# A change to a kernel

A Trainium2 kernel in raw Bass. Each change is traced through the code before it is run; then its result is given, and at the end why.

## The inputs

From the reference program:

~~~python
D_MODEL = 1024
BATCH = 1
SEQ = 1024
DEPTH = 1
DEC_BATCH = 8
DEC_SEQ = 8
PAST_LEN = 1024
PAGE_SIZE = 128
HEAD_DIM = 64
NSA_HEADS = 8
NSA_KV_HEADS = 2
NSA_GROUP = NSA_HEADS // NSA_KV_HEADS
NSA_W = NSA_HEADS * HEAD_DIM
NSA_KV_W = NSA_KV_HEADS * HEAD_DIM
CMP_LEN = 32
CMP_STRIDE = 16
CMP_HID = 128
SLC_BLOCK = 64
SLC_TOPK = 16
WINDOW = 512
RET_HEADS = 4
RET_W = RET_HEADS * HEAD_DIM
RET_CHUNK = 64
MEM_HEADS = 4
MEM_W = MEM_HEADS * HEAD_DIM
N_MEM = 256
MIX_W = NSA_W + RET_W + MEM_W
IN_SIZES = (NSA_W, 2 * NSA_KV_W, 2 * NSA_KV_W, 2 * NSA_KV_W, 3 * NSA_HEADS, NSA_W, RET_W, RET_W, RET_W, RET_W, MEM_W, MEM_W)
IN_W = 2 * NSA_W + 6 * NSA_KV_W + 3 * NSA_HEADS + 4 * RET_W + 2 * MEM_W
Q_BLOCK = 128
ROPE_BASE = 10000.0
EPS = 1e-6
NEG_INF = -1e30
SCALE = HEAD_DIM ** -0.5
kernel_name = 'hymba_nsa_retention_decoder_step'
_drawn_inputs = setup_inputs
def setup_inputs(seed: int = 0) -> dict:
    key = jax.random.key(seed)
    ks = jax.random.split(key, 24)
    f32 = jnp.float32
    nrm = lambda k, s, sc: jax.random.normal(k, s, f32) * sc
    n_pages = PAST_LEN // PAGE_SIZE
    n_used = DEC_BATCH * n_pages
    n_pool = n_used + n_used // 4
    wb = min(WINDOW, PAST_LEN)
    page_table = jax.random.permutation(ks[8], n_pool)[:n_used].reshape(DEC_BATCH, n_pages).astype(jnp.int32)
    return {
        'x_prompt': nrm(ks[0], (BATCH, SEQ, D_MODEL), 1.0),
        'mem_prompt': nrm(ks[1], (BATCH, N_MEM, D_MODEL), 1.0),
        'x_sample': nrm(ks[2], (DEC_BATCH, DEC_SEQ, D_MODEL), 1.0),
        'cache_nsa_cmp': nrm(ks[3], (DEPTH, n_pool, PAGE_SIZE, 2, NSA_KV_HEADS, HEAD_DIM), 1.0),
        'cache_nsa_slc': nrm(ks[4], (DEPTH, n_pool, PAGE_SIZE, 2, NSA_KV_HEADS, HEAD_DIM), 1.0),
        'cache_nsa_win': nrm(ks[5], (DEPTH, DEC_BATCH, wb, 2, NSA_KV_HEADS, HEAD_DIM), 1.0),
        'state_ret': nrm(ks[6], (DEPTH, DEC_BATCH, RET_HEADS, HEAD_DIM, HEAD_DIM), 1.0),
        'cache_mem': nrm(ks[7], (DEPTH, DEC_BATCH, N_MEM, 2, MEM_HEADS, HEAD_DIM), 1.0),
        'page_table': page_table,
        'ln_mix': 1.0 + nrm(ks[9], (DEPTH, D_MODEL), 0.05),
        'w_in': nrm(ks[10], (DEPTH, D_MODEL, IN_W), D_MODEL ** -0.5),
        'cmp_pe': nrm(ks[11], (DEPTH, 2, CMP_LEN, HEAD_DIM), 0.1),
        'cmp_w1': nrm(ks[12], (DEPTH, 2, CMP_LEN * HEAD_DIM, CMP_HID), (CMP_LEN * HEAD_DIM) ** -0.5),
        'cmp_b1': nrm(ks[13], (DEPTH, 2, CMP_HID), 0.02),
        'cmp_w2': nrm(ks[14], (DEPTH, 2, CMP_HID, HEAD_DIM), CMP_HID ** -0.5),
        'ret_gn': 1.0 + nrm(ks[15], (DEPTH, RET_W), 0.05),
        'ln_mem': 1.0 + nrm(ks[16], (DEPTH, D_MODEL), 0.05),
        'w_mem_kv': nrm(ks[17], (DEPTH, D_MODEL, 2 * MEM_W), D_MODEL ** -0.5),
        'w_out': nrm(ks[18], (DEPTH, MIX_W, D_MODEL), MIX_W ** -0.5),
        'ln_final': 1.0 + nrm(ks[19], (D_MODEL,), 0.05),
    }
def setup_inputs(seed=0):
    import zlib
    import numpy as np
    out = dict(_drawn_inputs(seed))
    spreads = {}
    factors = {'cache_nsa_cmp': 2.764,
     'cache_nsa_slc': 4.878,
     'cmp_pe': 5.637,
     'cmp_b1': 8.0,
     'ret_gn': 4.299,
     'cache_mem': 3.24}
    for name, (base, spread) in spreads.items():
        noise = np.random.default_rng([zlib.crc32(name.encode()), seed]).standard_normal(out[name].shape)
        drawn = base * np.exp(spread * noise) if base else spread * noise
        out[name] = jnp.asarray(drawn.astype(out[name].dtype))
    for name, factor in factors.items():
        out[name] = (out[name] * factor).astype(out[name].dtype)
    return out
~~~

## The kernel

This version passes the check below. Parts that the changes do not touch are left out, as marked.

~~~python
import numpy as np
import concourse.bass as bass
from concourse import mybir
F32 = mybir.dt.float32
F32R = mybir.dt.float32r
BF16 = mybir.dt.bfloat16
I32 = mybir.dt.int32
ALU = mybir.AluOpType
ACT = mybir.ActivationFunctionType
AX = mybir.AxisListType
D = 1024
T = 1024
NDB, DS = 8, 8
NS_TOK = NDB * DS
PAST, PAGE, NPOOL = 1024, 128, 80
NPG = PAST // PAGE
HD = 64
QT = T // 128
NT = QT + 1
NM = 256
WIN = 512
INW = 3352
KT = D // 128
SCALE = HD ** -0.5
EPS = 1e-6
NEG = -1e30
C_QN, C_KVC, C_KVS, C_KVW, C_G, C_ZN, C_QR, C_ZR, C_QM, C_ZM = 0, 512, 768, 1024, 1280, 1304, 1816, 2584, 2840, 3096
CHUNKS = [(0, 512), (512, 512), (1024, 280), (1304, 512), (1816, 512), (2328, 512), (2840, 512), (0, 512)]
# ... lines 29 to 73 left out
M_CAUSAL, M_TAIL, M_CMP, M_NEW, M_WINH = 0, 128, 256, 256 + 64 * QT, 256 + 64 * QT + 256
M_W = M_WINH + 8
class Region:
    def __init__(self, nc, at, tag):
        self.nc, self.at, self.tag = nc, at, tag
    def __call__(self, name, shape, dt=F32):
# ... lines 80 to 83 left out
class Link:
    def __init__(self, eng, sem):
        self.eng, self.sem, self.n = eng, sem, 0
    def do(self, ins):
        self.n += 1
        ins.then_inc(self.sem, 1)
    def wait(self):
        self.eng.wait_ge(self.sem, self.n)
    def step(self, ins):
        self.do(ins)
        self.wait()
def build(nc, io, stop="D"):
# ... lines 96 to 99 left out
    sem = {}
    def S(name):
        if name not in sem:
            sem[name] = nc.alloc_semaphore(name)
        return sem[name]
    hD = nc.dram_tensor("h_scratch", [T + NS_TOK, INW], F32, kind="Internal").ap()
# ... lines 106 to 119 left out
    ident = fix("ident", [128, 128])
    identb = fix("identb", [128, 128], BF16)
    colc = fix("colc", [128, 18])
    KCs = fix("KCs", [128, NDB, 64])
    VC = fix("VC", [64, NDB + 1, 128])
    KCp = fix("KCp", [128, 2, 64], F32R)
# ... lines 126 to 134 left out
    HST = 3
# ... lines 136 to 140 left out
    psum = nc.alloc_psum_tensor("psum", [128, 8 * 512], F32)
    bank = lambda b, n=512: psum[:, 512 * b:512 * b + n]
# ... lines 143 to 173 left out
    rp = Region(nc, arena, "p_")
    maskb = rp("maskb", [128, M_W], BF16)
    KS = rp("KS", [128, 2, 2, T], F32R)
    V = rp("V", [128, 2, QT, 128])
    KM = rp("KM", [128, 4, NM], F32R)
    VM = rp("VM", [128, 2, 256])
    split_at = rp.at
    QA = [rp(f"QA{i}", [128, 12, 128], F32R) for i in range(2)]
    QB = [rp(f"QB{i}", [128, 12, 128], F32R) for i in range(2)]
    rk = Region(nc, split_at, "pk_")
    Ktok = rk("Ktok", [128, 2, QT, 128])
    Kmt = rk("Kmt", [128, 2, 256])
    mraw = rk("mraw", [128, M_W])
    assert rk.at <= rp.at
    qd = [rp(f"qd{i}", [128, 12, 2, HD]) for i in range(2)]
# ... lines 189 to 203 stand in the diff
    SG = [ru(f"SG{i}", [128, 2, NPG, 256]) for i in range(2)]
    WG = [ru(f"WG{i}", [128, 2, 4, 256]) for i in range(2)]
    rm = Region(nc, s_at, "m_")
    MK = [rm(f"MK{i}", [128, 4, 2, 512]) for i in range(2)]
    KTm = rm("KTm", [128, 4, 2, NM])
    QM = rm("QM", [128, 2, NDB, 128])
    assert rm.at <= ru.at
    KTs = ru("KTs", [128, 2, PAST])
    KTw = ru("KTw", [128, 2, WIN])
    KTn = ru("KTn", [128, 2, NS_TOK])
    QP = ru("QP", [128, NDB, 128])
    PC = ru("PC", [128, 64])
    PW = ru("PW", [128, WIN + 64])
# ... lines 217 to 259 left out
    def split_w_hi(act, j):
        for half in range(2):
# ... lines 262 to 265 left out
            nc.scalar.copy(whi[j % 2][:, 4 * half:4 * half + 4, 0:w_n[j]], wraw[m % 2][:, :, 0:w_n[j]]).then_inc(S("w_hi"), 1)
    def split_w_lo(dve, j):
        for half in range(2):
# ... lines 269 to 271 left out
            nc.vector.tensor_tensor(wlo[j % 2][:, ks, 0:w_n[j]], wraw[m % 2][:, :, 0:w_n[j]],
                                    whi[j % 2][:, ks, 0:w_n[j]].bitcast(F32), ALU.subtract).then_inc(S("w_split"), 1)
# ... lines 274 to 308 left out
    def pool_compress(pool):
# ... lines 310 to 315 left out
        for u in range(NITEM):
            r = irows(u)
            pool.wait_ge(S("g_in"), 16 * (2 * NPG * (u + 1) if u < NDB // 2 else NDB * NPG + 1))
# ... lines 319 to 323 left out
    def pe_compress(pe):
# ... lines 325 to 327 left out
        nc.tensor.transpose(bank(7, 32), pe_raw[:], ident[0:32, 0:32]).then_inc(S("c_pe"), 1)
# ... lines 329 to 335 left out
        def tr(idx):
# ... lines 337 to 339 left out
            for g in range(4):
                if idx >= 1:
                    pe.wait_ge(S("c_lo"), 4 * (idx - 1) + g + 1)
                for j in range(4):
                    kk, kv = 2 * g + j // 2, j % 2
                    l = nc.tensor.transpose(bank(g)[:, 128 * j:128 * j + r], G2[0:r, v, kv, 2 * kk:2 * kk + 2, :], ident[0:r, 0:r])
                l.then_inc(S("c_tr"), 1)
        def hidden(idx):
# ... lines 348 to 357 left out
            for l in range(2):
                for kk in range(8):
                    first, last = l == 0 and kk == 0, l == 1 and kk == 7
# ... lines 361 to 365 left out
        def second(idx):
# ... lines 367 to 371 left out
            nb = 2 if u < NDB // 2 else 1
# ... lines 373 to 395 left out
    def act_compress(act):
        act.wait_ge(S("c_w1"), 32)
        for i in range(4):
            nc.scalar.copy(w1hi[:, i // 2, i % 2], w1raw[:, i // 2, i % 2]).then_inc(S("c_w1hi"), 1)
        def hi(idx):
            if idx >= 2:
                act.wait_ge(S("c_mm"), idx - 1)
            for g in range(4):
                act.wait_ge(S("c_tr"), 4 * idx + g + 1)
                dst, src = ct_views(idx, g, cthi)
                nc.scalar.copy(dst, src).then_inc(S("c_hi"), 1)
        def gelu(idx):
# ... lines 408 to 411 left out
            nc.scalar.activation(hid[idx % 2][:, 0:n, 0:63], bank(4 + idx % 2, 64 * n).rearrange("p (g c) -> p g c", c=64)[:, :, 0:63],
                                 ACT.Gelu_apprx_tanh, bias=small[:, 64 + idx % 2:65 + idx % 2]).then_inc(S("c_gelu"), 1)
# ... lines 414 to 421 left out
        for kv in range(2):
            rows = slice(64 * kv, 64 * kv + 64)
            nc.scalar.copy(KCp[rows, kv, :], psum[rows, 512 * 6:512 * 6 + 64]).then_inc(S("c_kcp_hi"), 1)
    def dve_compress(dve):
# ... lines 426 to 433 left out
        def lo(idx):
            for g in range(4):
                dve.wait_ge(S("c_hi"), 4 * idx + g + 1)
                dst, src = ct_views(idx, g, ctlo)
                hv, _ = ct_views(idx, g, cthi)
# ... lines 439 to 460 left out
        for kv in range(2):
            rows, other = slice(64 * kv, 64 * kv + 64), slice(64 - 64 * kv, 128 - 64 * kv)
            nc.vector.tensor_tensor(KCp[other, kv, :], psum[rows, 512 * 6:512 * 6 + 64], KCp[rows, kv, :].bitcast(F32), ALU.subtract).then_inc(S("c_kv"), 1)
    N_CKV = NIDX - 1 + 2
    def sp_retention(sp):
        sp.wait_ge(S("c_kv"), N_CKV)
        sp.dma_start(retc[:], io["c_ret"]).then_inc(S("r_const"), 16)
        sp.dma_start(gnb[:], io["ret_gn"].to_broadcast([128, 256])).then_inc(S("r_const"), 16)
# ... lines 469 to 481 left out
        sp.wait_ge(S("r_bd"), QT)
# ... lines 483 to 490 left out
    def pool_retention(pool):
        ch = Link(pool, S("r_pool"))
# ... lines 493 to 495 left out
        for n in range(NT):
# ... lines 497 to 510 left out
            pool.tensor_tensor(o[:, :, 1], rtmp[0:r, 2], rtmp[0:r, 3], ALU.add).then_inc(S("r_rope"), 1)
# ... lines 512 to 520 left out
    def pe_retention(pe):
# ... lines 522 to 540 left out
        def output(n):
# ... lines 542 to 566 left out
            else:
                l.then_inc(S("r_out"), 1)
                pe.wait_ge(S("r_qz"), 2)
                pe.wait_ge(S("r_kvr"), QT)
# ... lines 571 to 584 left out
    def act_retention(act):
        for n in range(NT):
# ... lines 587 to 590 left out
            nc.scalar.copy(RT[n % 2][:, :, 0:r], bank(0).rearrange("p (i c) -> p i c", i=4)[:, :, 0:r]).then_inc(S("r_rt"), 1)
        act.wait_ge(S("r_ve"), 1)
        nc.scalar.activation(small[:, 116:152], small[:, 80:116], ACT.Sqrt).then_inc(S("r_sd"), 1)
    def dve_retention(dve):
        ch = Link(dve, S("r_dve"))
# ... lines 596 to 610 left out
        def norm(n):
# ... lines 612 to 618 left out
            nc.vector.tensor_tensor(oc, o, mu.rearrange("p (h o) -> p h o", o=1).to_broadcast([r, 4, HD]), ALU.subtract).then_inc(S("r_o"), 1)
# ... lines 620 to 624 left out
        for n in range(NT):
            norm(n)
            dve.wait_ge(S("r_use"), n + 1)
            if n < QT:
# ... lines 629 to 635 left out
                nc.vector.tensor_scalar(BD[:, 1], kvt[:, 1], colc[:, 1:2], None, ALU.mult).then_inc(S("r_bd"), 1)
# ... lines 637 to 651 left out
        nc.vector.tensor_scalar(v, v, 1.0 / HD, EPS, ALU.mult, ALU.add).then_inc(S("r_ve"), 1)
        dve.wait_ge(S("r_sd"), 1)
        ch.step(nc.vector.reciprocal(rs, sd))
        rsqrt_polish(dve, ch, rs, v, small[:, 0:36])
        for n in range(NT):
            r = tile_rows(n)
            oc = OC[0:r, n].rearrange("p (h e) -> p h e", h=4)
            ch.step(nc.vector.tensor_tensor(oc, oc, rs[0:r, 4 * n:4 * n + 4].rearrange("p (h o) -> p h o", o=1).to_broadcast([r, 4, HD]), ALU.mult))
            nc.vector.tensor_tensor(OC[0:r, n], OC[0:r, n], gnb[0:r], ALU.mult).then_inc(S("r_done"), 1)
    def rsqrt_polish(dve, ch, y, v, tmp):
        ch.step(nc.vector.tensor_tensor(tmp, y, y, ALU.mult))
# ... lines 663 to 709 stand in the diff
    p_chunks, p_steps = prompt_schedule()
    def chunk_act(c):
        return p_chunks[c][0] == "p" and c % 2 == 0
    def chunks_before(c, test):
        return sum(test(k) for k in range(c))
    def wait_chunk_read(eng, c):
        if chunk_act(c):
            eng.wait_ge(S("pt_act"), chunks_before(c + 1, chunk_act))
        else:
            eng.wait_ge(S("pt_dve"), c + 1 - chunks_before(c + 1, chunk_act))
    p_index = [k for k, c in enumerate(p_chunks) if c[0] == "p"]
    p_rank = {c: n for n, c in enumerate(p_index)}
    last_chunk = {p_chunks[c][1]: c for c in p_index}
# ... lines 723 to 734 stand in the diff
        sp.dma_start(mraw[:], io["c_mask"]).then_inc(S("p_const"), 16)
        for br, c in enumerate((C_KVS, C_KVW)):
            sp.dma_start(Ktok[:, br], hD[0:T, c:c + 128].rearrange("(t p) n -> p t n", p=128)).then_inc(S("p_const"), 16)
            sp.dma_start(V[:, br], hD[0:T, c + 128:c + 256].rearrange("(t p) n -> p t n", p=128)).then_inc(S("p_const"), 16)
        sp.dma_start(Kmt[:], new_mem[:, 0:256].rearrange("(t p) n -> p t n", p=128)).then_inc(S("p_const"), 16)
        sp.dma_start(VM[:], new_mem[:, 256:512].rearrange("(t p) n -> p t n", p=128)).then_inc(S("p_const"), 16)
        for i in range(QT):
            rows = slice(128 * i, 128 * i + 128)
            if i >= 2:
                sp.wait_ge(S("p_tr"), q_last[i - 2] + 1)
            for j in range(2):
# ... lines 746 to 752 stand in the diff
                sp.dma_start(zt[i % 2][:, o:o + n], hD[rows, c:c + n]).then_inc(S(f"p_z{i % 2}"), 16)
    def pe_prompt(pe):
        pe.wait_ge(S("r_done"), NT)
        pe.wait_ge(S("p_const"), 16 * 7)
        for br in range(2):
            for half in range(2):
                for j in range(4):
                    l = nc.tensor.transpose(bank(2 * br + half)[:, 128 * j:128 * j + 128], Ktok[:, br, 4 * half + j, :], ident[:])
                l.then_inc(S("p_ktr"), 1)
        for pr in range(2):
            for mt in range(2):
                l = nc.tensor.transpose(bank(4)[:, 256 * pr + 128 * mt:256 * pr + 128 * mt + 128], Kmt[:, mt, 128 * pr:128 * pr + 128], ident[:])
# ... lines 765 to 807 stand in the diff
                for j in range(4):
                    l = nc.tensor.transpose(o[:, 128 * j:128 * j + 128], qd[i % 2][:, 4 * part + j], ident[:])
            else:
                _, i, part = kind
                pe.wait_ge(S("p_mix"), i + 1)
                for j in range(4):
# ... lines 814 to 836 stand in the diff
                qk(n)
            elif what == "t":
# ... lines 839 to 854 stand in the diff
            return (QB if lo else QA)[i % 2][:, 4 * part:4 * part + 4, :]
        return (xlo if lo else xhi)[:, 4 * part:4 * part + 4, tile_col(i):tile_col(i) + 128]
    def act_prompt(act):
        for n in range(4):
            br, half = n // 2, n % 2
            act.wait_ge(S("p_ktr"), n + 1)
            for kv in range(2):
                rows = slice(64 * kv, 64 * kv + 64)
                nc.scalar.copy(KS[rows, br, kv, 512 * half:512 * half + 512], psum[rows, 512 * n:512 * n + 512]).then_inc(S("p_khi"), 1)
        act.wait_ge(S("p_ktr"), 5)
        for par in range(2):
# ... lines 866 to 891 stand in the diff
        ch = Link(dve, S("p_dve"))
        for n in range(4):
            br, half = n // 2, n % 2
            for kv in range(2):
                rows, other = slice(64 * kv, 64 * kv + 64), slice(64 - 64 * kv, 128 - 64 * kv)
                ks = slice(512 * half, 512 * half + 512)
                dve.wait_ge(S("p_khi"), 2 * n + kv + 1)
                nc.vector.tensor_tensor(KS[other, br, kv, ks], psum[rows, 512 * n:512 * n + 512], KS[rows, br, kv, ks].bitcast(F32), ALU.subtract).then_inc(S("p_klo"), 1)
        for par in range(2):
            rows, other = slice(64 * par, 64 * par + 64), slice(64 - 64 * par, 128 - 64 * par)
            dve.wait_ge(S("p_khi"), 9 + par)
            nc.vector.tensor_tensor(KM[other, par::2, :], psum[rows, 2048:2560].rearrange("p (h m) -> p h m", h=2), KM[rows, par::2, :].bitcast(F32), ALU.subtract).then_inc(S("p_klo"), 1)
# ... lines 904 to 946 stand in the diff
        ch.do(pool.tensor_tensor(m[0:r, 768:1024].rearrange("p (h d) -> p h d", d=HD), om, z[0:r, 768:1024].rearrange("p (h d) -> p h d", d=HD), ALU.mult))
        ch.step(pool.tensor_tensor(mn, on[:, :, 0], on[:, :, 1], ALU.add))
        ch.step(pool.tensor_tensor(mn, mn, on[:, :, 2], ALU.add))
        pool.tensor_tensor(m[0:r, 0:512], m[0:r, 0:512], z[0:r, 0:512], ALU.mult).then_inc(S(done), 1)
# ... lines 951 to 957 stand in the diff
            pool_mix(pool, ch, 128, Oi[:, 0:24].rearrange("p (h b) d -> p h b d", b=3), Oi[:, 24:28], OC[:, i], zt[i % 2], mx[i % 2], "p_mix")
    NPAIR = NDB // 2
    T_NEWS, T_NEWW, T_CMP = 12, 13, 14
# ... lines 961 to 967 stand in the diff
        sp.wait_ge(S("p_pv"), len(p_index))
        sp.wait_ge(S("p_norm"), P_DONE)
        rows = hD[T:T + NS_TOK, :]
        for kv in range(2):
            sp.dma_start(qs[:, :, kv, :], rows[:, 256 * kv:256 * kv + 256].rearrange("p (g d) -> p g d", g=4)).then_inc(S("s_const"), 16)
        sp.dma_start(qms[:], rows[:, C_QM:C_QM + 256]).then_inc(S("s_const"), 16)
        sp.dma_start(kvn[:], rows[:, C_KVS:C_KVS + 512]).then_inc(S("s_const"), 16)
        sp.dma_start(csum[:], io["c_sum"]).then_inc(S("s_const"), 16)
        sp.dma_start(cblk[:], io["c_blk"]).then_inc(S("s_const"), 16)
        for b in range(NDB):
# ... lines 978 to 999 left out
        for b in range(NDB):
            sp.dma_start(on_s[DS * b:DS * b + DS], oD[64 * b:64 * b + 64, :].rearrange("(h s) (r d) -> s h r d", s=DS, d=HD)).then_inc(S("on_in"), 16)
# ... lines 1002 to 1005 left out
    def pool_sample(pool):
        ch = Link(pool, S("s_pool"))
        pool.wait_ge(S("p_tr"), len(p_chunks))
        pool.wait_ge(S("p_pv"), len(p_index))
        pool.wait_ge(S("p_norm"), P_DONE)
        pool.wait_ge(S("p_mix"), QT)
# ... lines 1012 to 1014 left out
        pool.memset(rs3[:], 1.0).then_inc(S("s_zero"), 1)
        pool.wait_ge(S("on_in"), 16 * 2 * NDB)
        pool.wait_ge(S("s_z"), 64)
        g = gs[:].rearrange("p (r h o) -> p h r o", r=3, o=1).to_broadcast([NS_TOK, 8, 3, HD])
        ch.step(pool.tensor_tensor(on_s[:], on_s[:], g, ALU.mult))
        pool_mix(pool, ch, NS_TOK, on_s, om_s[:], OC[0:NS_TOK, QT], zs, ms, "s_mix")
    def pe_sample(pe):
# ... lines 1022 to 1028 stand in the diff
        for pr in range(2):
            l = nc.tensor.transpose(bank(1)[:, 64 * pr:64 * pr + 64], qms[:, 128 * pr:128 * pr + 128], ident[0:64, 0:64])
        for br in range(2):
            l = nc.tensor.transpose(bank(1)[:, 128 + 64 * br:192 + 64 * br], kvn[:, 256 * br:256 * br + 128], ident[0:64, 0:64])
        l.then_inc(S("s_qtr"), 1)
        def m_keys(b):
            pe.wait_ge(S(f"m_in{b // 4}"), 64)
            if b >= 2:
# ... lines 1037 to 1062 left out
        for p in range(NPAIR):
# ... lines 1064 to 1086 left out
            nc.tensor.matmul(bank(4, 64), identb[:], maskb[:, M_NEW + 64 * p:M_NEW + 64 * p + 64], start=False, stop=True).then_inc(S("s_qk"), 1)
# ... lines 1088 to 1094 left out
            nc.tensor.matmul(bank(2, 64), identb[:], maskb[:, M_NEW + 64 * p:M_NEW + 64 * p + 64], start=False, stop=True).then_inc(S("s_qk"), 1)
# ... lines 1096 to 1131 left out
    def ring_copy(eng, copy, i, sem):
# ... lines 1133 to 1135 left out
        if c < 6:
            if p >= 1:
                eng.wait_ge(S("s_qk"), 3 * p)
            dst = KTs[:, c // 2, 512 * (c % 2):512 * (c % 2) + 512] if c < 4 else KTw[:, c - 4, :]
            copy(dst, src).then_inc(sem, 1)
# ... lines 1141 to 1145 left out
        if w == 128:
            copy(PTS[:, part[0][0]:part[0][0] + 4, :], src.rearrange("p (j c) -> p j c", j=4)).then_inc(sem, 1)
        else:
            i1 = copy(PTS[0:64, T_NEWS:T_NEWS + 2, :], src[0:64, 0:256].rearrange("p (j c) -> p j c", j=2))
            i1.then_inc(S("s_part"), 1)
            copy(PTS[0:63, T_CMP, :], src[0:63, 256:384]).then_inc(sem, 1)
    def s_scores(j):
        return [psum[:, 512 * 7 + 384:512 * 7 + 447], psum[:, 512 * 3:512 * 3 + 576], psum[:, 0:1088]][j]
    def act_sample(act):
        act.wait_ge(S("s_qtr"), 1)
        act.wait_ge(S("s_zero"), 4)
        for kv in range(2):
            rows = slice(64 * kv, 64 * kv + 64)
            for par in range(2):
                c0 = 64 * par + 32 * kv
                nc.scalar.copy(QP[rows, par::2, c0:c0 + 32].rearrange("p b (g s) -> p b g s", g=4),
                               psum[rows, 0:256].rearrange("p (g b s) -> p b g s", g=4, b=NDB)[:, par::2]).then_inc(S("s_qpart"), 1)
        for r in range(2):
            rows = slice(64 * r, 64 * r + 64)
            for pr in range(2):
                for c in range(4):
                    c0 = 32 * c + 8 * (2 * pr + r)
                    nc.scalar.copy(QM[rows, pr, c::4, c0:c0 + 8],
                                   psum[rows, 512 + 64 * pr:576 + 64 * pr].rearrange("p (b s) -> p b s", b=NDB)[:, c::4]).then_inc(S("s_qpart"), 1)
        nc.scalar.copy(KTn[:], psum[:, 640:768].rearrange("p (r c) -> p r c", r=2)).then_inc(S("s_q"), 1)
        for g in range(2):
# ... lines 1172 to 1174 left out
            nc.scalar.activation(PM[:], bank(4 + g, 256), ACT.Exp, bias=snb[:, g:g + 1], scale=SCALE, accum_out=ssm[:, g:g + 1]).then_inc(S("m_exp"), 1)
# ... lines 1176 to 1178 left out
            nc.scalar.copy(PTS[:, 0:2, :], bank(6, 256).rearrange("p (j c) -> p j c", j=2)).then_inc(S("m_pt"), 1)
        for p in range(NPAIR):
            base = (6 + NSC) * p
            def exp(j):
# ... lines 1183 to 1185 left out
                dst = (PC[:, 0:63], PW[:], PSl[:])[j]
                nc.scalar.activation(dst, s_scores(j), ACT.Exp, bias=snb[:, 4 + j:5 + j], scale=SCALE, accum_out=ssm[:, 4 + j:5 + j]).then_inc(S("s_exp"), 1)
# ... lines 1188 to 1194 left out
        for g in range(2):
            act.wait_ge(S("s_xtr"), g + 1)
            nc.scalar.copy(xhi[:, 4 * g:4 * g + 4, T:T + NS_TOK], bank(g, 256).rearrange("p (k c) -> p k c", k=4)).then_inc(S("s_xhi"), 1)
    def dve_sample(dve):
        ch = Link(dve, S("s_dve"))
        dve.wait_ge(S("s_zero"), 4)
        for g in range(2):
# ... lines 1202 to 1208 left out
            nc.vector.tensor_scalar(snb[:, g:g + 1], smx[:, g:g + 1], -SCALE, None, ALU.mult).then_inc(S("m_nb"), 1)
# ... lines 1210 to 1216 left out
            nc.vector.tensor_scalar(t, t, ssm[:, 2 + g:3 + g], None, ALU.mult).then_inc(S("m_o"), 1)
        for p in range(NPAIR):
            base = (6 + NSC) * p
            def top(j):
# ... lines 1221 to 1224 left out
                nc.vector.tensor_scalar(snb[:, 4 + j:5 + j], smx[:, 4 + j:5 + j], -SCALE, None, ALU.mult).then_inc(S("s_nb"), 1)
# ... lines 1226 to 1231 left out
            nc.vector.tensor_scalar(PC[:, 0:63], PC[:, 0:63], ssm[:, 8:9], None, ALU.mult).then_inc(S("s_pcn"), 1)
# ... lines 1233 to 1262 left out
        for g in range(2):
            dve.wait_ge(S("s_xhi"), g + 1)
            dst = (slice(None), slice(4 * g, 4 * g + 4), slice(T, T + NS_TOK))
            nc.vector.tensor_tensor(xlo[dst], bank(g, 256).rearrange("p (k c) -> p k c", k=4), xhi[dst].bitcast(F32), ALU.subtract).then_inc(S("s_xlo"), 1)
    OUT_W = (MEMJ + 1, MEMJ + 2)
    def sp_out(sp):
# ... lines 1269 to 1275 left out
        for t in range(NT):
            r = tile_rows(t)
            sp.wait_ge(S("d_y"), t + 1)
            dst = io["y_prompt"][0, 128 * t:128 * t + 128, :] if t < QT else io["y_sample"].rearrange("b s d -> (b s) d")
# ... lines 1280 to 1309 left out
        ch = Link(dve, S("d_dve"))
# ... lines 1311 to 1328 left out
    with nc.Block() as block:
        @block.sync
        def _(sp):
# ... lines 1332 to 1340 left out
            if on("B"):
# ... lines 1342 to 1346 left out
                kv = lambda c: hD[0:T, c:c + 256]
# ... lines 1348 to 1370 left out
        def _(pe):
# ... lines 1372 to 1404 left out
        def _(act):
# ... lines 1406 to 1423 left out
            if on("B"):
                act.wait_ge(S("w_in0"), 16)
                split_w_hi(act, 1)
                for q, (j, t) in enumerate(proj_jobs):
# ... lines 1428 to 1435 left out
                    src, dst = psum[0:r, 512 * (q % 8):512 * (q % 8) + 512], hst[q % HST][0:r]
# ... lines 1437 to 1455 left out
        def _(dve):
# ... lines 1457 to 1463 left out
            nc.vector.tensor_copy(identb[:], ident[:]).then_inc(S("identb"), 1)
# ... lines 1465 to 1502 left out
        def _(pool):
            if on("B"):
                for q, (j, t) in enumerate(proj_jobs):
                    r, n = tile_rows(t), w_n[j]
                    wait_evac(pool, q)
                    if j == MEMJ:
                        dst = new_mem[128 * (t - NT):128 * (t - NT) + 128, :]
                    else:
                        dst = hD[128 * t:128 * t + r, CHUNKS[j][0]:CHUNKS[j][0] + n]
# ... lines 1512 to 1526 left out
def kernel(**inputs):
# ... lines 1528 to 1531 left out
    for name, a in {**inputs, **constants()}.items():
        a = np.ascontiguousarray(a)
        arrays[f"in_{name}"] = a
        io[name] = nc.dram_tensor(f"in_{name}", a.shape, mybir.dt.from_np(a.dtype), kind="ExternalInput").ap()
    for name, shape in _OUTS:
        io[name] = nc.dram_tensor(f"out_{name}", shape, F32, kind="ExternalOutput").ap()
# ... lines 1538 to 1540 left out
~~~

## The check

Each version is built for the chip and then run in the instruction-level simulator with its race detector on. The run must end, and the outputs must be finite and agree with the reference within bounds. A version can fail by a data race, a semaphore race, a deadlock, NaN or inf, wrong values, a read of memory that it has not written, or a refusal by the build. The simulator fills memory that was never written with NaN and refuses most reads of bytes that still belong to an earlier tile.

## Change 1, to the kernel above

~~~diff
--- before.py
+++ after.py
@@ -189,15 +189,15 @@
     zt = [rp(f"zt{i}", [128, D]) for i in range(2)]
     gt = [rp(f"gt{i}", [128, 24]) for i in range(2)]
     P = [rp(f"P{i}", [128, T]) for i in range(2)]
-    NPT = 2
+    NPT = 3
     PTs = [rp(f"PT{i}", [128, 512]) for i in range(NPT)]
     Oi = rp("Oi", [128, 28, HD])
     mx = [rp(f"mx{i}", [128, D]) for i in range(2)]
     ssum = rp("ssum", [128, 2, 28])
     gw = rp("gw", [128, 2, 28])
-    nb = rp("nb", [128, 4])
-    mxv = rp("mxv", [128, 4])
-    rw = rp("rw", [128, 2, 7])
+    NNB = 6
+    nb = rp("nb", [128, 2 * NNB])
+    rw = rp("rw", [128, 2, 8])
     assert rp.at <= LIMIT, (rp.at, LIMIT)
     ru = Region(nc, split_at - (split_at - arena) + (2 * M_W + 31) // 32 * 32, "s_")
     s_at = ru.at
@@ -663,47 +663,60 @@
         ch.step(nc.vector.tensor_tensor(tmp, tmp, v, ALU.mult))
         ch.step(nc.vector.tensor_scalar(tmp, tmp, -0.5, 1.5, ALU.mult, ALU.add))
         ch.step(nc.vector.tensor_tensor(y, y, tmp, ALU.mult))
-    UN = 28
-    GRP = 7
-    def unit(u):
-        i, l = u // UN, u % UN
-        if l >= 24:
-            return i, l - 24, 3, 0, NM
-        h, b = l // 3, l % 3
-        if b == 2:
-            return i, h, b, 0, 64
-        k0 = 0 if b == 0 else max(0, i - WIN // 128)
-        return i, h, b, k0, 128 * (i + 1 - k0)
+    UN = 18
+    SM = 28
+    GROUPS = (0, 7, 15, 22, SM)
+    NG = len(GROUPS) - 1
+    def group(num):
+        return sum(num >= g for g in GROUPS) - 1
+    def softmaxes(v):
+        i, l = v // UN, v % UN
+        base = 1024 * (v % 2)
+        if l >= 16:
+            return [(24 + 2 * (l - 16) + r, 3, 2 * (l - 16) + r, 0, NM, [(base + 512 * r, NM)], 256 * r) for r in range(2)]
+        h, k0 = l // 2, 0 if l % 2 == 0 else max(0, i - WIN // 128)
+        n = 128 * (i + 1 - k0)
+        halves = [(base, n)] if n <= 512 else [(base, n // 2), (base + 512, n // 2)]
+        if l % 2 == 0:
+            return [(3 * h, 0, h, 0, n, halves, 0)]
+        return [(3 * h + 1, 1, h, k0, n, halves, 0), (3 * h + 2, 2, h, 0, 64, [(base + 512 + 448, 64)], 640)]
+    def tiles_of(v):
+        return [(a, k, min(128, s[4])) for a, s in enumerate(softmaxes(v)) for k in range((s[4] + 127) // 128)]
     def prompt_schedule():
         chunks, steps, waiting = [], [], []
         def add(c):
             chunks.append(c)
             steps.append(("t", len(chunks) - 1))
         def pv():
-            c = waiting.pop()
+            c = waiting.pop(0)
             steps.append(("pv", c))
-            _, u, first, n = chunks[c]
-            nk = (unit(u)[4] + 127) // 128
-            if first + n == nk and u % GRP == GRP - 1:
-                steps.append(("norm", u // GRP))
+            _, v, tiles = chunks[c]
+            for a, k, _ in tiles:
+                s = softmaxes(v)[a]
+                if 128 * (k + 1) >= s[4] and s[0] + 1 in GROUPS:
+                    steps.append(("norm", NG * (v // UN) + group(s[0])))
         for part in range(3):
             add(("q", 0, part))
-        steps.append(("qk", 0))
-        for u in range(UN * QT):
-            i, l = u // UN, u % UN
-            if u + 1 < UN * QT:
-                steps.append(("qk", u + 1))
-            nk = (unit(u)[4] + 127) // 128
-            for first in range(0, nk, 4):
-                add(("p", u, first, min(4, nk - first)))
-                if waiting:
+        for v in range(2):
+            steps.extend([("qk", v), ("sm", v)])
+        for v in range(UN * QT):
+            i, l = v // UN, v % UN
+            if v + 2 < UN * QT:
+                steps.append(("qk", v + 2))
+            tiles = tiles_of(v)
+            for first in range(0, len(tiles), 4):
+                add(("p", v, tiles[first:first + 4]))
+                if len(waiting) == 2:
                     pv()
                 waiting.append(len(chunks) - 1)
-            if i >= 1 and l in (8, 10):
-                add(("x", i - 1, (l - 8) // 2))
-            if i + 1 < QT and l in (14, 17, 20):
-                add(("q", i + 1, (l - 14) // 3))
-        pv()
+            if v + 2 < UN * QT:
+                steps.append(("sm", v + 2))
+            if i >= 1 and l in (5, 7):
+                add(("x", i - 1, (l - 5) // 2))
+            if i + 1 < QT and l in (9, 11, 13):
+                add(("q", i + 1, (l - 9) // 2))
+        while waiting:
+            pv()
         for part in range(2):
             add(("x", QT - 1, part))
         return chunks, steps
@@ -723,12 +736,17 @@
     q_last = {c[1]: k for k, c in enumerate(p_chunks) if c[0] == "q"}
     x_last = {c[1]: k for k, c in enumerate(p_chunks) if c[0] == "x"}
     split_rank = {c: n for n, c in enumerate([k for k, c in enumerate(p_chunks) if c[0] != "p"])}
-    def s_view(u, t):
-        n = unit(u)[4]
-        base = 1024 * (u % 2)
-        if n <= 512:
-            return t[:, base:base + n]
-        return t[:, base:base + 1024].rearrange("p (a b) -> p a b", a=2)[:, :, 0:n // 2]
+    pv_done, n_pv = {}, 0
+    for what, n in p_steps:
+        if what == "pv":
+            n_pv += 1
+        elif what == "norm":
+            pv_done[n] = n_pv
+    def s_view(s):
+        at, n = s[5][0]
+        if len(s[5]) == 1:
+            return psum[:, at:at + n]
+        return psum[:, at:at + 1024].rearrange("p (a b) -> p a b", a=2)[:, :, 0:n]
     def sp_prompt(sp):
         sp.wait_ge(S("r_done"), NT)
         sp.wait_ge(S("out_done"), 16 * (7 + 2 + 4))
@@ -746,7 +764,7 @@
                 sp.dma_start(qd[i % 2][:, 0:8, j, :], hD[rows, 0:512].rearrange("p (h d) -> p h d", d=HD)).then_inc(S(f"p_q{i % 2}"), 16)
                 sp.dma_start(qd[i % 2][:, 8:12, j, :], hD[rows, C_QM:C_QM + 256].rearrange("p (h d) -> p h d", d=HD)).then_inc(S(f"p_q{i % 2}"), 16)
             if i >= 2:
-                sp.wait_ge(S("p_norm"), 4 * (i - 1))
+                sp.wait_ge(S("p_norm"), NG * (i - 1))
                 sp.wait_ge(S("p_mix"), i - 1)
             sp.dma_start(gt[i % 2][:], hD[rows, C_G:C_G + 24]).then_inc(S(f"p_g{i % 2}"), 16)
             for o, c, n in ((0, C_ZN, 512), (512, C_ZR, 256), (768, C_ZM, 256)):
@@ -765,43 +783,43 @@
         l.then_inc(S("p_ktr"), 1)
         pe.wait_ge(S("p_klo"), 10)
         pe.wait_ge(S("p_maskb"), 1)
-        def qk(u):
-            i, h, b, k0, n = unit(u)
-            if u % UN == 0:
+        def qk(v):
+            i = v // UN
+            if v % UN == 0:
                 pe.wait_ge(S("pt_dve"), chunks_final_dve(q_last[i]))
-            if u >= 2:
-                pe.wait_ge(S("p_exp"), u - 1)
-            hq = h if b < 3 else 8 + h
-            base = 1024 * (u % 2)
-            halves = 1 if n <= 512 else 2
-            w = n // halves
-            for a in range(halves):
-                o = psum[:, base + 512 * a:base + 512 * a + w]
-                keys = slice(128 * k0 + w * a, 128 * k0 + w * a + w)
-                k = KM[:, h, keys] if b == 3 else KCp[:, h // 4, :] if b == 2 else KS[:, b, h // 4, keys]
-                masks = []
-                if b == 2:
-                    masks.append((o, M_CMP + 64 * i))
-                if b == 1 and i >= WIN // 128 and a == 0:
-                    masks.append((o[:, 0:128], M_TAIL))
-                if b < 2 and a == halves - 1:
-                    masks.append((o[:, w - 128:w], M_CAUSAL))
-                nc.tensor.matmul(o, QA[i % 2][:, hq, :], k, start=True, stop=False)
-                l = nc.tensor.matmul(o, QB[i % 2][:, hq, :], k, start=False, stop=not masks)
-                for n_m, (om, at) in enumerate(masks):
-                    l = nc.tensor.matmul(om, identb[:], maskb[:, at:at + om.shape[1]], start=False, stop=n_m == len(masks) - 1)
+            if v >= 2:
+                pe.wait_ge(S("p_exp"), sm_count(v - 2))
+            for s in softmaxes(v):
+                _, b, h, k0, n, views, _ = s
+                for a, (at, w) in enumerate(views):
+                    o = psum[:, at:at + w]
+                    keys = slice(128 * k0 + w * a, 128 * k0 + w * a + w)
+                    k = KM[:, h, keys] if b == 3 else KCp[:, h // 4, :] if b == 2 else KS[:, b, h // 4, keys]
+                    masks = []
+                    if b == 2:
+                        masks.append((o, M_CMP + 64 * i))
+                    if b == 1 and i >= WIN // 128 and a == 0:
+                        masks.append((o[:, 0:128], M_TAIL))
+                    if b < 2 and a == len(views) - 1:
+                        masks.append((o[:, w - 128:w], M_CAUSAL))
+                    hq = h if b < 3 else 8 + h
+                    nc.tensor.matmul(o, QA[i % 2][:, hq, :], k, start=True, stop=False)
+                    l = nc.tensor.matmul(o, QB[i % 2][:, hq, :], k, start=False, stop=not masks)
+                    for n_m, (om, m_at) in enumerate(masks):
+                        l = nc.tensor.matmul(om, identb[:], maskb[:, m_at:m_at + om.shape[1]], start=False, stop=n_m == len(masks) - 1)
             l.then_inc(S("p_qk"), 1)
         def transposes(c):
             kind = p_chunks[c]
-            if c >= 2:
-                wait_chunk_read(pe, c - 2)
-            o = bank(4 + c % 2)
+            if c >= 3:
+                wait_chunk_read(pe, c - 3)
+            o = bank(4 + c % 3)
             if kind[0] == "p":
-                _, u, first, n = kind
-                pe.wait_ge(S("p_exp"), u + 1)
-                w = min(128, unit(u)[4])
-                for j in range(n):
-                    l = nc.tensor.transpose(o[0:w, 128 * j:128 * j + 128], P[u % 2][:, 128 * (first + j):128 * (first + j) + w], ident[:])
+                _, v, tiles = kind
+                sms = softmaxes(v)
+                pe.wait_ge(S("p_exp"), sm_count(v) - len(sms) + 1 + tiles[-1][0])
+                for j, (a, k, w) in enumerate(tiles):
+                    at = sms[a][6] + 128 * k
+                    l = nc.tensor.transpose(o[0:w, 128 * j:128 * j + 128], P[v % 2][:, at:at + w], ident[:])
             elif kind[0] == "q":
                 _, i, part = kind
                 pe.wait_ge(S(f"p_q{i % 2}"), 64 * (i // 2 + 1))
@@ -814,23 +832,18 @@
                     l = nc.tensor.transpose(o[:, 128 * j:128 * j + 128], mx[i % 2][:, 512 * part + 128 * j:512 * part + 128 * j + 128], ident[:])
             l.then_inc(S("p_tr"), 1)
         def pv(c):
-            _, u, first, n = p_chunks[c]
-            i, h, b, k0, keys = unit(u)
+            _, v, tiles = p_chunks[c]
+            i, sms = v // UN, softmaxes(v)
             wait_chunk_read(pe, c)
-            if first == 0 and u % GRP == 0 and u >= 2 * GRP:
-                pe.wait_ge(S("p_norm"), u // GRP - 1)
-            nk = (keys + 127) // 128
-            o = psum[:, 512 * (6 + u // GRP % 2) + HD * (u % GRP):512 * (6 + u // GRP % 2) + HD * (u % GRP) + HD]
-            for j in range(n):
-                k = first + j
-                if b == 3:
-                    v = VM[:, k, HD * h:HD * h + HD]
-                elif b == 2:
-                    v = VC[:, NDB, HD * (h // 4):HD * (h // 4) + HD]
-                else:
-                    v = V[:, b, k0 + k, HD * (h // 4):HD * (h // 4) + HD]
-                w = min(128, keys)
-                l = nc.tensor.matmul(o, PTs[p_rank[c] % NPT][0:w, 128 * j:128 * j + 128], v, start=k == 0, stop=k == nk - 1)
+            for j, (a, k, w) in enumerate(tiles):
+                num, b, h, k0, keys = sms[a][0:5]
+                g = NG * i + group(num)
+                if k == 0 and num in GROUPS and g >= 1:
+                    pe.wait_ge(S("p_norm"), g)
+                at = 512 * 7 + HD * (num - GROUPS[group(num)])
+                kv = HD * (h // 4)
+                val = VM[:, k, HD * h:HD * h + HD] if b == 3 else VC[0:w, NDB, kv:kv + HD] if b == 2 else V[:, b, k0 + k, kv:kv + HD]
+                l = nc.tensor.matmul(psum[:, at:at + HD], PTs[p_rank[c] % NPT][0:w, 128 * j:128 * j + 128], val, start=k == 0, stop=128 * (k + 1) >= keys)
             l.then_inc(S("p_pv"), 1)
         for what, n in p_steps:
             if what == "qk":
@@ -839,16 +852,17 @@
                 transposes(n)
             elif what == "pv":
                 pv(n)
+    def sm_count(v):
+        return SM * (v // UN) + softmaxes(v)[-1][0] + 1
     def chunks_final_dve(c):
         return c + 1 - chunks_before(c + 1, chunk_act)
     def pt_copy(eng, copy, c, sem):
-        _, u, _, n = p_chunks[c]
-        w = min(128, unit(u)[4])
+        n, w = len(p_chunks[c][2]), max(t[2] for t in p_chunks[c][2])
         r = p_rank[c]
         eng.wait_ge(S("p_tr"), c + 1)
         if r >= NPT:
             eng.wait_ge(S("p_pv"), r - NPT + 1)
-        copy(PTs[r % NPT][0:w, 0:128 * n], bank(4 + c % 2)[0:w, 0:128 * n]).then_inc(sem, 1)
+        copy(PTs[r % NPT][0:w, 0:128 * n], bank(4 + c % 3)[0:w, 0:128 * n]).then_inc(sem, 1)
     def split_dst(c, lo):
         kind, i, part = p_chunks[c]
         if kind == "q":
@@ -866,26 +880,27 @@
             rows = slice(64 * par, 64 * par + 64)
             nc.scalar.copy(KM[rows, par::2, :], psum[rows, 2048:2560].rearrange("p (h m) -> p h m", h=2)).then_inc(S("p_khi"), 1)
         for what, n in p_steps:
-            if what == "qk":
-                u, i = n, n // UN
-                act.wait_ge(S("p_nb"), u + 1)
-                if u >= 2:
-                    act.wait_ge(S("p_tr"), last_chunk[u - 2] + 1)
-                if u % UN == 0 and i >= 2:
-                    act.wait_ge(S("p_norm"), 4 * (i - 1))
-                keys = unit(u)[4]
-                dst = P[u % 2][:, 0:keys]
-                if keys > 512:
-                    dst = dst.rearrange("p (a b) -> p a b", a=2)
-                nc.scalar.activation(dst, s_view(u, psum), ACT.Exp, bias=nb[:, u % 4:u % 4 + 1], scale=SCALE,
-                                     accum_out=ssum[:, i % 2, u % UN:u % UN + 1]).then_inc(S("p_exp"), 1)
+            if what == "sm":
+                v, i = n, n // UN
+                if v >= 2:
+                    act.wait_ge(S("p_tr"), last_chunk[v - 2] + 1)
+                if v % UN == 0 and i >= 2:
+                    act.wait_ge(S("p_norm"), NG * (i - 1))
+                act.wait_ge(S("p_nb"), sm_count(v))
+                for s in softmaxes(v):
+                    g = SM * i + s[0]
+                    dst = P[v % 2][:, s[6]:s[6] + s[4]]
+                    if len(s[5]) == 2:
+                        dst = dst.rearrange("p (a b) -> p a b", a=2)
+                    nc.scalar.activation(dst, s_view(s), ACT.Exp, bias=nb[:, g % NNB:g % NNB + 1], scale=SCALE,
+                                         accum_out=ssum[:, i % 2, s[0]:s[0] + 1]).then_inc(S("p_exp"), 1)
             elif what == "t":
                 if p_chunks[n][0] != "p":
                     kind, i, part = p_chunks[n]
                     act.wait_ge(S("p_tr"), n + 1)
                     if kind == "q" and i >= 2:
                         act.wait_ge(S("p_qk"), UN * (i - 1))
-                    nc.scalar.copy(split_dst(n, False), bank(4 + n % 2).rearrange("p (j c) -> p j c", j=4)).then_inc(S("p_shi"), 1)
+                    nc.scalar.copy(split_dst(n, False), bank(4 + n % 3).rearrange("p (j c) -> p j c", j=4)).then_inc(S("p_shi"), 1)
                 elif chunk_act(n):
                     pt_copy(act, nc.scalar.copy, n, S("pt_act"))
     def dve_prompt(dve):
@@ -904,43 +919,43 @@
         nc.vector.tensor_copy(maskb[:], mraw[:]).then_inc(S("p_maskb"), 1)
         ch.step(nc.vector.memset(gw[:, :, 24:28], 1.0))
         for what, n in p_steps:
-            if what == "qk":
-                u, i = n, n // UN
-                if u % UN == 0:
+            if what == "sm":
+                v, i = n, n // UN
+                if v % UN == 0:
                     dve.wait_ge(S(f"p_g{i % 2}"), 16 * (i // 2 + 1))
                     g = gt[i % 2][:].rearrange("p (b h) -> p h b", b=3)
                     w = gw[:, i % 2, 0:24].rearrange("p (h b) -> p h b", b=3)
                     ch.do(nc.vector.tensor_copy(w[:, :, 0:2], g[:, :, 1:3]))
                     ch.do(nc.vector.tensor_copy(w[:, :, 2], g[:, :, 0]))
                     ch.wait()
-                dve.wait_ge(S("p_qk"), u + 1)
-                sv = s_view(u, psum)
-                if u >= 4:
-                    dve.wait_ge(S("p_nb"), u - 3)
-                ch.step(nc.vector.tensor_reduce(out=mxv[:, u % 4:u % 4 + 1], in_=sv, op=ALU.max, axis=AX.X if unit(u)[4] <= 512 else AX.XY))
-                if u >= 4:
-                    dve.wait_ge(S("p_exp"), u - 3)
-                nc.vector.tensor_scalar(nb[:, u % 4:u % 4 + 1], mxv[:, u % 4:u % 4 + 1], NEG / 10, -SCALE, ALU.max, ALU.mult).then_inc(S("p_nb"), 1)
+                dve.wait_ge(S("p_qk"), v + 1)
+                for s in softmaxes(v):
+                    g = SM * i + s[0]
+                    if g >= NNB:
+                        dve.wait_ge(S("p_exp"), g - NNB + 1)
+                    m = nb[:, NNB + g % NNB:NNB + g % NNB + 1]
+                    ch.step(nc.vector.tensor_reduce(out=m, in_=s_view(s), op=ALU.max, axis=AX.X if len(s[5]) == 1 else AX.XY))
+                    nc.vector.tensor_scalar(nb[:, g % NNB:g % NNB + 1], m, NEG / 10, -SCALE, ALU.max, ALU.mult).then_inc(S("p_nb"), 1)
             elif what == "t":
                 if p_chunks[n][0] != "p":
                     dve.wait_ge(S("p_shi"), split_rank[n] + 1)
-                    nc.vector.tensor_tensor(split_dst(n, True), bank(4 + n % 2).rearrange("p (j c) -> p j c", j=4), split_dst(n, False).bitcast(F32), ALU.subtract).then_inc(S("pt_dve"), 1)
+                    nc.vector.tensor_tensor(split_dst(n, True), bank(4 + n % 3).rearrange("p (j c) -> p j c", j=4), split_dst(n, False).bitcast(F32), ALU.subtract).then_inc(S("pt_dve"), 1)
                 elif not chunk_act(n):
                     pt_copy(dve, nc.vector.tensor_copy, n, S("pt_dve"))
             elif what == "norm":
-                i, g = n // 4, n % 4
-                us = slice(GRP * g, GRP * g + GRP)
-                w = rw[:, n % 2]
+                i, g = n // NG, n % NG
+                us, n_g = slice(GROUPS[g], GROUPS[g + 1]), GROUPS[g + 1] - GROUPS[g]
+                w = rw[:, n % 2, 0:n_g]
                 if n >= 2:
                     dve.wait_ge(S("p_norm"), n - 1)
                 ch.step(nc.vector.tensor_scalar(w, ssum[:, i % 2, us], 1e-30, None, ALU.max))
                 ch.step(nc.vector.reciprocal(w, w))
                 ch.step(nc.vector.tensor_tensor(w, w, gw[:, i % 2, us], ALU.mult))
-                dve.wait_ge(S("p_pv"), p_rank[last_chunk[GRP * n + GRP - 1]] + 1)
+                dve.wait_ge(S("p_pv"), pv_done[n])
                 if g == 0 and i >= 1:
                     dve.wait_ge(S("p_mix"), i)
-                nc.vector.tensor_tensor(Oi[:, us, :], bank(6 + n % 2, GRP * HD).rearrange("p (u d) -> p u d", d=HD),
-                                        w.rearrange("p (u o) -> p u o", o=1).to_broadcast([128, GRP, HD]), ALU.mult).then_inc(S("p_norm"), 1)
+                nc.vector.tensor_tensor(Oi[:, us, :], bank(7, n_g * HD).rearrange("p (u d) -> p u d", d=HD),
+                                        w.rearrange("p (u o) -> p u o", o=1).to_broadcast([128, n_g, HD]), ALU.mult).then_inc(S("p_norm"), 1)
     def pool_mix(pool, ch, r, on, om, oc, z, m, done):
         mn = m[0:r, 0:512].rearrange("p (h d) -> p h d", d=HD)
         ch.do(pool.tensor_tensor(m[0:r, 512:768], oc, z[0:r, 512:768], ALU.mult))
@@ -951,7 +966,7 @@
     def pool_prompt(pool):
         ch = Link(pool, S("p_pool"))
         for i in range(QT):
-            pool.wait_ge(S("p_norm"), 4 * (i + 1))
+            pool.wait_ge(S("p_norm"), NG * (i + 1))
             pool.wait_ge(S(f"p_z{i % 2}"), 48 * (i // 2 + 1))
             if i >= 2:
                 pool.wait_ge(S("p_tr"), x_last[i - 2] + 1)
@@ -961,7 +976,7 @@
     S_CHUNKS = [[(0, 128), (1, 128), (2, 128), (3, 128)], [(4, 128), (5, 128), (6, 128), (7, 128)],
                 [(8, 128), (9, 128), (10, 128), (11, 128)], [(T_NEWS, 64), (T_NEWW, 64), (T_CMP, 63)]]
     NSC = len(S_CHUNKS)
-    P_DONE = UN * QT // GRP
+    P_DONE = NG * QT
     def sp_sample(sp):
         sp.wait_ge(S("p_mix"), QT)
         sp.wait_ge(S("p_tr"), len(p_chunks))
@@ -1022,7 +1037,7 @@
         pe.wait_ge(S("s_const"), 96)
         pe.wait_ge(S("pt_dve"), chunks_final_dve(len(p_chunks) - 1))
         pe.wait_ge(S("pt_act"), chunks_before(len(p_chunks), chunk_act))
-        pe.wait_ge(S("p_exp"), UN * QT)
+        pe.wait_ge(S("p_exp"), SM * QT)
         pe.wait_ge(S("p_norm"), P_DONE)
         for g in range(4):
             l = nc.tensor.transpose(bank(0)[:, 64 * g:64 * g + 64], qs[:, g], ident[0:64, 0:64])
~~~

### Trace

1. Hunks in order.
 - Buffers: `NPT` 2→3 (`PTs`), `nb` becomes [128,12] with `NNB = 6`, `mxv` goes, `rw` is [128,2,8].
 - Schedule: 18 units v per query tile carry 28 softmaxes. `GROUPS=(0,7,15,22,28)`, `NG=4`, qk runs two units ahead, "sm" steps are new, pv lags two chunks.
 - `pv_done` and `s_view(s)` are new.
 - SP waits use `NG`.
 - PE: qk writes banks 0-3, transposes rotate over banks 4-6, pv writes bank 7 only. The `p_exp` and `p_norm` waits are recounted.
 - `pt_copy` takes the widest w. ACT and DVE run on "sm" steps.
 - norm has variable size. The Pool, `P_DONE` and `pe_sample` counts follow.

2. Score layout. Odd l holds a window softmax and a compressed one. Do they overlap? At i=0 the window is [base,128] and compressed is [base+960,64]. At i=4..7 n=640, giving views (base,320) and (base+512,320), which end at base+832. Compressed starts at base+960, so they are disjoint. Memory units use base and base+512, 256 wide. Even l at i=7 has n=1024, in two views of 512. No matmul crosses a bank. In `P` (1024 columns) the window takes 0..639, compressed 640..703, memory 0..511. All fit.

3. Accumulation in a shared bank. The compressed group's `start=True` clears bits in the bank of the window's second half. The window's matmuls, masks included, are issued earlier on PE, and TensorE completes matmuls in order; the Trainium skill's PSUM page says only bits are cleared, not data. The window sum is finished by then. With n=640 the causal mask covers columns 192..319 of view 1 and the tail mask 0..127 of view 0, as the keys require.

4. Score bank reuse. qk(v) waits `p_exp` ≥ sm_count(v-2). For v=2 that is 1; v=3 needs 3; v=18 needs sm_count(16)=26. ACT waits `p_nb` ≥ sm_count(v) before any exp of v, and each `p_nb` follows a stepped reduce. So DVE has left those banks before ACT enters, and ACT before PE returns. DVE working on v+1 is in the other bank pair.

5. `nb` slots. Slot g%6 is rewritten after `p_exp` ≥ g-5, so exp g-6 is complete. The maximum sits in column 6+g%6; its former reader is the tensor_scalar whose `p_nb` preceded that exp. Can this wait block? The softmax 27 of l=17 needs exp 21, which belongs to l=14, three units back in ACT's order. It cannot.

6. P reuse. ACT's sm(v) waits `p_tr` ≥ last_chunk[v-2]+1, and sm(v+2) stands after all chunks of v. PE's transpose waits `sm_count(v) - len(sms) + 1 + tiles[-1][0]`. For v=1 and a=0 this is 3-2+1+0=2, softmax 1 done; with a=1 it is 3. Correct.

7. Transpose banks. Chunk c takes bank 4+c%3 after `wait_chunk_read(pe, c - 3)`. Chunks 0..2 have no such wait. Bank 4 held Kmt, read before `p_klo` ≥ 10. Bank 6 held the compression output; its DVE reads signal `c_kv`, and SP starts retention only at `N_CKV`, with `r_done` after it. Retention's other bank readers are left out and are not guessed at.

8. Mixed chunks. Chunk 4 (v=1, i=0) has tiles w=128 and w=64, and `pt_copy` copies 128 rows of both. Are rows 64..127 of columns 128..255 of bank 5 unwritten? The q chunk 1 wrote all 128 rows and 512 columns of bank 5; chunks 0 and 2 did so for banks 4 and 6. The bytes are old finite values, ordered by the c-3 wait. pv reads `PTs[...][0:w]` with w=64 against `VC[0:w,...]`, so they never enter a product. At i=3 five tiles split 4+1 and the last copy is 64 rows.

9. PTs slots. Rank r waits `p_pv` ≥ r-2, thus pv of rank r-3. When t(r) is added, `waiting` holds r-2 and r-1, so pv(r-3) is an earlier step. FIFO `pop(0)` keeps k order within a softmax, so no two accumulation groups are open in bank 7 together.

10. Bank 7. Group sizes are 7,8,7,6, at most 8·64=512 columns. Starts at 7, 15, 22 are the first softmaxes of l=5, 10, 15, so no chunk straddles groups. PE's first tile of group g waits `p_norm` ≥ g, which means norm g-1 has read the bank. DVE waits `pv_done[n]`, counted at the norm's place in the steps. Offsets match `Oi[:, us, :]`, and 3h+b order fits the Pool view.

11. norm reads `ssum` before its `p_pv` wait. Is the exp ordered? In the steady state it follows t(c), t(c+1), t(c+2); at least one index is odd or a q/x chunk, and there DVE waits `p_tr` or `p_shi` beyond chunk c, whose transpose waited the exp. At the tail the final pv has no later chunk, so parity decides. P chunks: i=0..2 give 18 each (54); i=3 gives 8+16+2=26; i=4..7 give 34 each (136); total 216. Before the last p stand 215 p, 24 q, 14 x, so its index is 253, odd. DVE copies it, waiting `p_tr` ≥ 254. The order holds.

12. Tile boundary. sm(18i) sits at l=16 of i-1. ACT waits `p_norm` ≥ 4(i-1) before reusing `ssum`, met by norms of i-2. SP's gate reload has the same count. q splits at l=9,11,13 precede qk(18i) and wait `p_qk` ≥ 18(i-1). norm 4i waits `p_mix` ≥ i, which needs 4i norms, all earlier. x transposes at l=5,7 need the same mix; the previous tile's last pv has popped by l=1 or l=2. Every wait names an earlier step or an earlier engine in the same step, so no cycle appears.

13. Totals. Exps number 28·8=224=`SM*QT`; norms 32=`P_DONE`. `rw` is 8 wide and w reuse waits norm n-2. New space is about 2 KiB for PT; the arena base and `LIMIT` are unseen, so that sum cannot be formed. Operands stay legal: DVE and ACT read PSUM, DVE writes SBUF.

14. Weighing. No fault was found. The riskiest new access is the last norm's read of `ssum`, closed by `eng.wait_ge(S("p_tr"), c + 1)` at chunk 253 on DVE. The stale rows in mixed chunks are closed by `[0:w]` in pv. What remains is the unseen space limit. The forecast is a pass.

Verdict before the run: it passes the check (chance of passing: 85 in 100).

### Result

The version passed the check.

## Why change 1 passed

A near version deadlocked:

~~~text
DeadlockException: Deadlock detected!
simulate(): machine quiescent with 15 timeline(s) still parked — deadlock:
  Core 0: PE waits for DVE, DVE waits for PE.
  Core 0: PE is stuck at I-5266 (Matmult, kernel.py:844): p_norm (Sem137) is 1 and must be >= 2. DVE I-11717 (TensorTensor, kernel.py:955) would add 1, but DVE is stuck at it; 30 more instructions would add to it.
  Core 0: DVE is stuck at I-11717 (TensorTensor, kernel.py:955): p_pv (Sem139) is 9 and must be >= 10. PE I-5266 (Matmult, kernel.py:844) would add 1, but PE is stuck at it; 206 more instructions would add to it.
[cut]
~~~

From that version to this one (the hunks that bear on the fault; 3 others are left out):

~~~diff
--- before.py
+++ after.py
@@ -666,6 +666,8 @@
     UN = 18
     SM = 28
-    GRP = 7
-    NG = SM // GRP
+    GROUPS = (0, 7, 15, 22, SM)
+    NG = len(GROUPS) - 1
+    def group(num):
+        return sum(num >= g for g in GROUPS) - 1
     def softmaxes(v):
         i, l = v // UN, v % UN
@@ -692,6 +694,6 @@
             for a, k, _ in tiles:
                 s = softmaxes(v)[a]
-                if 128 * (k + 1) >= s[4] and s[0] % GRP == GRP - 1:
-                    steps.append(("norm", NG * (v // UN) + s[0] // GRP))
+                if 128 * (k + 1) >= s[4] and s[0] + 1 in GROUPS:
+                    steps.append(("norm", NG * (v // UN) + group(s[0])))
         for part in range(3):
             add(("q", 0, part))
@@ -836,8 +838,8 @@
             for j, (a, k, w) in enumerate(tiles):
                 num, b, h, k0, keys = sms[a][0:5]
-                g = NG * i + num // GRP
-                if k == 0 and num % GRP == 0 and g >= 1:
+                g = NG * i + group(num)
+                if k == 0 and num in GROUPS and g >= 1:
                     pe.wait_ge(S("p_norm"), g)
-                at = 512 * 7 + HD * (num % GRP)
+                at = 512 * 7 + HD * (num - GROUPS[group(num)])
                 kv = HD * (h // 4)
                 val = VM[:, k, HD * h:HD * h + HD] if b == 3 else VC[0:w, NDB, kv:kv + HD] if b == 2 else V[:, b, k0 + k, kv:kv + HD]
~~~

The weak place is `pv`. It raises `p_pv` once per chunk, after the last tile, but may wait for `p_norm` in front of any tile. All groups share bank 7, so group g may start only after norm g-1. `GROUPS = (0, 7, 15, 22, SM)` starts the later groups at softmaxes 7, 15 and 22, the first ones of l=5, 10 and 15. A chunk never spans two units, so the wait comes before any matmul of its chunk, and the previous group's last chunk has already raised `p_pv`.

The near version cut at multiples of 7. Unit l=9 holds softmaxes 13 and 14, and at i=0 both tiles lie in one chunk, the tenth p chunk. Tile 13 ended group 1; tile 14 opened group 2 and waited for `p_norm` 2. Norm 1 waited for `p_pv` 10, which only that chunk's last matmul adds. The message shows exactly this: `p_norm` 1 of 2 at PE, `p_pv` 9 of 10 at DVE.

The deciding rule comes from the code and the message: a wait inside a chunk must not depend on that chunk's own final increment. The groups of up to eight need 8·64 = 512 columns, one bank, and `rw` widened to 8.

The trace in hindsight. The forecast was right. Step 10 decided it: "so no chunk straddles groups", with starts at l=5, 10 and 15, which recount correctly. It did not spell out the cycle that a straddling chunk would cause. Step 12 is loose: "popped by l=1 or l=2". The previous tile's last pv pops with the second p chunk, so at l=1 for i=1..3 and at l=0 for i=4..7; its conclusion stands. The recounts of 216 p chunks, last index 253, 224 exps and 32 norms hold. Step 7 left retention's bank readers open and step 13 the space limit, both on left-out lines; the pass settles both for the build and the simulator. A chip run is not run.

To carry over. When work is batched so that one semaphore increment covers several tiles, check each wait inside the batch: if it needs a consumer that waits for that same increment, the two deadlock; one cure, taken here, is to make group boundaries coincide with batch boundaries.
